# A change to a kernel

A Trainium2 kernel in raw Bass. Each change is traced through the code before it is run; then its result is given, and at the end why.

## The inputs

From the reference program:

~~~python
D_MODEL = 1024
BATCH = 1
SEQ = 256
DEPTH = 4
CHUNK = 64
N_MIXERS = 3
HEAD_DIM = 64
N_HEADS = D_MODEL // HEAD_DIM
D_FF = -(-8 * D_MODEL // (3 * 256)) * 256
RMS_EPS = 1e-6
ROPE_THETA = 10000.0
RW_DECAY_LORA = max(32, int(round(1.8 * D_MODEL ** 0.5 / 32)) * 32)
RW_AAA_LORA = max(32, int(round(1.8 * D_MODEL ** 0.5 / 32)) * 32)
RW_MV_LORA = max(32, int(round(1.3 * D_MODEL ** 0.5 / 32)) * 32)
RW_GATE_LORA = max(32, int(round(0.6 * D_MODEL ** 0.8 / 32)) * 32)
RW_GN_EPS = HEAD_DIM * 1e-5
SB_QBLOCK = 128
DS_TOPK_MAX = 256
DS_IDX_HEADS = 8
DS_IDX_DIM = 64
DS_QBLOCK = CHUNK
DS_IN_WIDTH = 3 * D_MODEL + DS_IDX_HEADS * DS_IDX_DIM + DS_IDX_DIM + DS_IDX_HEADS
N_RWKV = (DEPTH + 2) // 3
N_SB = (DEPTH + 1) // 3
N_DSA = DEPTH // 3
DEPTH_2 = 2
N_HEADS_A = 8
N_HEADS_B = 8
D_A = N_HEADS_A * HEAD_DIM
D_B = N_HEADS_B * HEAD_DIM
D_MIX = D_A + D_B
D_IN = 4 * D_A + 4 * D_B
DILATED_PATTERNS = ((128, 1), (512, 4), (2048, 16))
MOBA_BLOCK = 256
def setup_inputs(seed=0):
    out = dict(first_inputs(seed))
    for name, value in second_inputs(seed + 1).items():
        if name != "x":
            out[name + "_2"] = value
    return out
def setup_inputs(seed=0):
    import zlib
    import numpy as np
    out = dict(_drawn_inputs(seed))
    spreads = {}
    factors = {'norm_mix': 2.905,
     'norm_ffn': 3.805,
     'rw_w1': 8.0,
     'rw_w2': 8.0,
     'rw_a0': 3.064,
     'rw_v0': 8.0,
     'rw_v1': 3.494,
     'rw_v2': 3.455,
     'rw_k_k': 5.496,
     'rw_k_a': 3.096,
     'rw_ln_w': 7.155,
     'rw_ln_b': 6.515,
     'ds_q_norm': 8.0,
     'ds_k_norm': 8.0,
     'pre_norm_gain_2': 3.163,
     'post_norm_gain_2': 19.067,
     'b_ada_2': 3.278}
    for name, (base, spread) in spreads.items():
        noise = np.random.default_rng([zlib.crc32(name.encode()), seed]).standard_normal(out[name].shape)
        drawn = base * np.exp(spread * noise) if base else spread * noise
        out[name] = jnp.asarray(drawn.astype(out[name].dtype))
    for name, factor in factors.items():
        out[name] = (out[name] * factor).astype(out[name].dtype)
    return out
~~~

## The kernel

This version passes the check below. Parts that the changes do not touch are left out, as marked.

~~~python
from contextlib import ExitStack
import numpy as np
import concourse.bass as bass
from concourse import mybir
ALU = mybir.AluOpType
ACT = mybir.ActivationFunctionType
F32 = mybir.dt.float32
F32R = mybir.dt.float32r
I32 = mybir.dt.int32
AX_X = mybir.AxisListType.X
P = 128
D = 1024
S = 256
KD = D // P
# ... lines 15 to 81 left out
    off, at = {}, 0
# ... lines 83 to 86 left out
class Book:
# ... lines 88 to 91 left out
    def up(self, name, *keys):
        self.n[name] += 1
        for k in keys:
            self.value[name, k] = self.n[name]
        return self.sems[name], 1
    def now(self, name):
        return self.sems[name], self.n[name]
    def mark(self, name, key):
        self.value[name, key] = self.n[name]
    def at(self, name, key):
        return self.sems[name], 1 if self.rehearsal else self.value[name, key]
# ... lines 103 to 105 left out
def build(nc, A, out_ap, OFF, NCONST):
    ctx = ExitStack()
    with ctx:
# ... lines 109 to 112 left out
        X = sb("X", [P, KD, S])
# ... lines 114 to 118 left out
        BUF = {}
        with ExitStack() as over:
            H_, X_ = (over.enter_context(nc.sbuf_tensor(n_, [P, 2, 2048], F32R)) for n_ in ("HH", "XH"))
            E_ = over.enter_context(nc.sbuf_tensor("XE", [P, 2, 14 * 256], F32R))
        HH, HL, XH, XL, XHe, XLe = (t[:, i, :] for t in (H_, X_, E_) for i in range(2))
        for i in (2, 3, 11, 14, 0, 1, 4, 5, 6, 7, 8, 9, 10, 12, 13):
            BUF[i] = sb(f"B{i}", [P, 2048])
        rstd = sb("rstd", [P, S])
# ... lines 127 to 130 left out
        small = sb("small", [P, 128])
# ... lines 132 to 138 left out
        book = Book({n: sem(f"s_{n}") for n in ("unit", "mm", "hi", "act", "lo", "dve", "pool")})
        up, at, mark = book.up, book.at, book.mark
# ... lines 141 to 150 left out
        def FM(i):
            return BUF[i][:, :].rearrange("p (k t) -> p k t", k=KD)
        def TM(i):
            return BUF[i][:, :].rearrange("p (j c) -> p j c", j=2)
        def two(ap):
            return ap.rearrange("p (k t) -> p k t", k=2)
# ... lines 157 to 166 left out
        def FR(t):
            return t[:, :].rearrange("p (k t) -> p k t", t=S)
# ... lines 169 to 249 left out
        def PS(*key):
            return PSB[bank_of[key]]
        def bank(e, key, *free):
            i = cur["first"] + cur["bank"] % (8 - cur["first"])
            cur["bank"] += 1
            for ev in bank_free.get(i, ()):
                e.wait_ge(*at(*ev))
            bank_free[i], bank_of[key] = free, i
            return PSB[i]
# ... lines 259 to 283 left out
        def barrier(e, me, name, others=("mm", "unit", "act", "dve", "pool")):
            mark(me, name)
            if me == "mm":
                mark("unit", name)
            for o in others:
                if o != me and not (me == "mm" and o == "unit"):
                    e.wait_ge(*at(o, name))
# ... lines 291 to 301 left out
            e.wait_ge(book.sems["lo"], u + 1)
# ... lines 303 to 315 left out
        def fm_block(e, key, kt, src, ready, *free):
            o = bank(e, key, *free)
            for k0, kn, u in next_units(kt):
                fm_unit(e, key, o, kt, k0, kn, u, src, ready)
# ... lines 320 to 322 left out
                e.wait_ge(book.sems["lo"], u + 1)
# ... lines 324 to 337 left out
                e.wait_ge(book.sems["lo"], u + 1)
# ... lines 339 to 356 left out
        def hi(e, count=2):
            for u in range(cur["hi"], min(cur["hi"] + count, len(units))):
                j, k0, kn = units[u]
                e.wait_ge(s_raw[j % RAW], landed[j])
                if u >= UNITS:
                    e.wait_ge(book.sems["unit"], u - UNITS + 1)
                e.activation(wh[:, u % UNITS, 0:kn * 256], raw[:, j % RAW, k0 * 256:(k0 + kn) * 256], ACT.Copy).then_inc(*up("hi"))
                cur["hi"] = u + 1
        def lo(e, count=2):
            for u in range(cur["lo"], min(cur["lo"] + count, len(units))):
                j, k0, kn = units[u]
                e.wait_ge(book.sems["hi"], u + 1)
                e.wait_ge(s_raw[j % RAW], landed[j])
                if u >= UNITS:
                    e.wait_ge(book.sems["unit"], u - UNITS + 1)
                e.tensor_tensor(wl[:, u % UNITS, 0:kn * 256], raw[:, j % RAW, k0 * 256:(k0 + kn) * 256],
                                wh[:, u % UNITS, 0:kn * 256].bitcast(F32), ALU.subtract).then_inc(*up("lo"))
                cur["lo"] = u + 1
# ... lines 375 to 402 left out
        def col(name, k, a=0):
            c = COL[name] + a * KD + k
            return cols[:, c:c + 1]
# ... lines 406 to 410 left out
        rb = rstd[:, :].unsqueeze(1).to_broadcast([P, 2, S])
# ... lines 412 to 415 left out
        ident = C("ident")
# ... lines 417 to 505 left out
                        e.wait_ge(book.sems["lo"], last_unit[j - RAW] + 1)
# ... lines 507 to 515 left out
        def pe_rms(e, key, sq, tag, fresh=None):
            o = bank(e, key, ("act", (key, "ln")))
            if tag is None:
                for k in range(KD):
                    e.wait_ge(*at("act", ("sq", fresh, k // 2)))
                    i = e.matmul(o[:, 0:S], C("ones1024"), sq[:, k, :], start=k == 0, stop=k == KD - 1, skip_group_check=True)
            else:
                e.wait_ge(*at("pool", ("sq", tag, 2)))
                for k in (0, 1, 6, 7):
                    if k == 6:
                        e.wait_ge(*at("act", ("sq", tag, 3)))
                    i = e.matmul(o[:, 0:S], C("ones1024"), SQ[:, k, :], start=k == 0, stop=k == 7, skip_group_check=True)
            i.then_inc(*up("mm", key))
# ... lines 529 to 604 left out
        def pe_rwkv(e, layer, n):
            h, sq = FM(0), FM(6)
# ... lines 607 to 659 left out
            V, pTM, bTM, kTM = TM(2), TM(3), TM(1), TM(8)
# ... lines 661 to 798 left out
                    product(o, j, par, Tt, tile_of(Lk, j, par), True).then_inc(*up("mm", ("u", n, 2 * j, par)))
# ... lines 800 to 905 left out
        def pe_stickbreak(e, layer):
# ... lines 907 to 911 left out
            q_, k_, V = FM(1), FM(4), TM(5)
            h = parts_of(HH, HL)
            sp_, at_ = sb_pairs(BUF[0]), sb_pairs(BUF[8])
            def block(name, g):
                ready = [[("dve", ("xl", "f", layer - 1, k // 2))] for k in range(KD)] if (name, g) == ("q", 0) else None
                if name == "v":
                    tm_block(e, ("sb", "v", g), h, None, ("dve", ("sb", "v", g)))
                else:
                    fm_block(e, ("sb", name, g), KD, h, ready, ("dve", ("sb", name, g)))
# ... lines 921 to 1004 left out
        def pe_softmax_attn(e, L, q_, k_, V):
# ... lines 1006 to 1019 left out
            def values(p_):
                o = bank(e, (L, "pv", p_), ("act", (L, "pv", p_)))
                for hh in (2 * p_, 2 * p_ + 1):
                    rows_ = slice(64 * (hh % 2), 64 * (hh % 2) + 64)
                    e.wait_ge(*at("act", (L, "pT", hh)))
                    e.matmul(o[rows_, 0:256], V[:, 0, hh * HD:hh * HD + HD], pT[hh % 5][:, 0:256], start=True, stop=False, skip_group_check=True)
                    i = e.matmul(o[rows_, 128:256], V[:, 1, hh * HD:hh * HD + HD], pT[hh % 5][:, 256:384], start=False, stop=True, skip_group_check=True)
# ... lines 1027 to 1041 left out
        def pe_rope(e, key, xs, rot, m, *ready):
            o = bank(e, key, ("dve", key))
            for ev in ready:
# ... lines 1045 to 1065 stand in the diff
                    i = e.matmul(o[:, S + 8 * jj:S + 8 * jj + 8], hf[:, k, jj * P:jj * P + P], wk[:, k, 128:136],
# ... lines 1067 to 1076 stand in the diff
                    e.wait_ge(*at("act", ("ds", "sq " + name, 3)))
                    e.matmul(o[:, :], C("bavg"), sq[:, 2 * g:2 * g + 2, :], start=True, stop=True,
                             skip_group_check=True).then_inc(*up("mm", ("ds", "avg " + name, g)))
            def rope(name, dst, g):
                pe_rope(e, ("ds", "rope " + name, g), dst[:, 2 * g:2 * g + 2, :], "rot1", 2, ("dve", ("ds", "norm " + name, g)))
            block("q", 0)
            e.wait_ge(*at("pool", ("ds", "rope ki")))
            for e_ in range(8):
                rows_ = slice(64 * (e_ % 2), 64 * (e_ % 2) + 64)
                o = bank(e, ("ds", "idx", e_), ("act", ("ds", "relu", e_)))
                e.matmul(o[:, 0:128], qi[rows_, e_ // 2, 0:128], ki[rows_, 0, 0:128], start=True, stop=True, skip_group_check=True)
                e.matmul(o[:, 128:384], qi[rows_, e_ // 2, 128:256], ki[rows_, 0, :], start=True, stop=True,
# ... lines 1089 to 1093 left out
            for i in range(1, 4):
                block("k", i)
                rope("q", q_, i - 1)
# ... lines 1097 to 1104 left out
            barrier(e, "mm", ("ds", 1))
            pe_softmax_attn(e, "ds", q_, k_, V)
            barrier(e, "mm", ("ds", 2))
            pe_out_proj(e, layer, parts_of(XH, XL), [[("dve", ("ol", layer, k // 2))] for k in range(KD)])
            pe_mod(e, 11)
        def pe_hybrid(e, layer):
            L = ("hy", layer)
            q_, k_, V = FM(1), FM(4), TM(5)
# ... lines 1113 to 1121 left out
            def block(name, g, engine="dve"):
                first = (name, g) == ("q", 0)
                (tm_block if name == "v" else fm_block_8)(e, (L, name, g), h, [[("dve", (L, "hl", k))] for k in range(KD)] if first else None,
                                                          (engine, (L, name, g)))
# ... lines 1126 to 1231 left out
        def act_rstd(e, key):
            e.wait_ge(*at("mm", key))
            e.activation(rstd[:, :], PSB[bank_of[key]][:, 0:S], ACT.Ln, bias=bias_eps).then_inc(*up("act", (key, "ln")))
            e.wait_ge(*at("act", (key, "ln")))
            e.activation(rstd[:, :], rstd[:, :], ACT.Exp, scale=-0.5).then_inc(*up("act", (key, "rstd")))
        def act_square(e, tag, src, g, *ready):
            for ev in ready:
                e.wait_ge(*at(*ev))
            e.activation(SQ[:, 2 * g:2 * g + 2, :], src[:, 2 * g:2 * g + 2, :], ACT.Square).then_inc(*up("act", ("sq", tag, g)))
        def act_split(e, src, hi_, key, done):
            e.wait_ge(*at("dve", key))
            e.activation(hi_, src, ACT.Copy).then_inc(*up("act", done))
        def act_add_x(e, tag, layer, gain):
            log_and_exp(e)
            key = "o" if tag == "o" else "d"
            for g in range(4):
                count = 6 if tag == "f" else 2
                hi(e, count if g < 3 else count - 2)
                if tag == "f" and g < 3:
                    e.wait_ge(*at("unit", ("d", layer, g)))
                    e.wait_ge(*(at("dve", ("d", layer, g - 2)) if g > 1 else at("dve", ("ac", layer, 9 + g))))
                    e.activation(two(BUF[6][:, (g % 2) * 512:(g % 2) * 512 + 512]), twin(("d", layer, g))[1], ACT.Copy).then_inc(*up("act", ("d rest", layer, g)))
                if gain is not None:
                    name, a = gain
                    e.wait_ge(*at("dve", (key, layer, g)))
                    for k in (2 * g, 2 * g + 1):
                        e.activation(FR(HH)[:, k, :], X[:, k, :], ACT.Copy, scale=col(name, k, a)).then_inc(*up("act", ("xh", tag, layer, k)))
                act_square(e, (tag, layer), X, g, ("dve", (key, layer, g)))
            if gain is not None:
                hi(e)
# ... lines 1262 to 1279 left out
        def act_ada(e, t):
# ... lines 1281 to 1283 left out
            e.activation(ada_rows, PS("ada", t)[:, 0:P], ACT.Copy).then_inc(*up("act", ("ada", t)))
        def act_ffn(e, layer):
            barrier(e, "act", ("ffn", layer))
            sil = [BUF[6][:, 0:512], BUF[6][:, 512:1024]]
            act_ = [BUF[6][:, 1024:1536], BUF[6][:, 1536:2048]]
            def rest(key, i, dst):
                e.wait_ge(*at("unit", (key, layer, i)))
                e.activation(two(dst), twin((key, layer, i))[1], ACT.Copy).then_inc(*up("act", (key + " rest", layer, i)))
            def rounded(i):
                act_split(e, act_[i % 2], hs(2 * i, 2)[0], ("ac", layer, i), ("hh", layer, i))
            for i in range(11):
                hi(e)
                if i == 0:
                    act_rstd(e, ("rms f", layer))
# ... lines 1298 to 1309 left out
                if i >= 2:
                    e.wait_ge(*at("dve", ("hl", layer, i - 2)))
                rest("u", i, act_[i % 2])
# ... lines 1313 to 1319 stand in the diff
                act_rstd(e, ("rms w", n))
            R_, k_, v_, cum, a_, vmix, kk, sq = FM(4), FM(5), FM(13), FM(7), FM(8), FM(14), FM(9), FM(6)
            def rounded(m, hi_, g, *free):
# ... lines 1323 to 1325 left out
                e.activation(pair(hi_, g), mix_slot(g), ACT.Copy).then_inc(*up("act", ("xmh", n, m, g)))
# ... lines 1327 to 1329 left out
            def evac(m, g, dst):
                e.wait_ge(*at("unit", ("full", n, m, g)))
                i = e.activation(dst[:, 2 * g:2 * g + 2, :], two(PS("full", n, m, g)[:, :]), ACT.Copy)
                if m == 1:
                    e.wait_ge(*at("mm", ("g", n)))
                    for u in range(2):
                        i = e.activation(kk[:, 2 * g + u, :], PS("full", n, m, g)[:, u * S:u * S + S], ACT.Copy, scale=col("rw_k_k", 2 * g + u, n))
                i.then_inc(*up("act", ("full", n, m, g)))
            def sigmoids(key, g, bias, dst, a):
# ... lines 1339 to 1341 left out
                e.activation(dst[:, 2 * g + 1, :], o[:, S:2 * S], ACT.Sigmoid, bias=col(bias, 2 * g + 1, a)).then_inc(*up("act", (key, n, g)))
            for g in range(4):
                e.wait_ge(*at("dve", ("h", n, 2 * g + 1)))
                e.activation(d[:, 2 * g:2 * g + 2, 0:1], h[:, 2 * g:2 * g + 2, 0:1], ACT.Copy, scale=-1.0).then_inc(*up("act", ("d0", n, g)))
                if n == 0:
                    e.activation(X[:, 2 * g:2 * g + 2, :], two(PS("x", g)[:, :]), ACT.Copy).then_inc(*up("act", ("x", g)))
# ... lines 1348 to 1353 left out
            e.activation(lor[64:128, :], PS("wa", n)[64:128, 0:S], ACT.Copy).then_inc(*up("act", ("wa", n)))
# ... lines 1355 to 1362 left out
            def key_squares(g):
                e.wait_ge(*at("act", ("full", n, 1, g)))
                e.activation(sq[:, 2 * g:2 * g + 2, :], kk[:, 2 * g:2 * g + 2, :], ACT.Square).then_inc(*up("act", ("kksq", n, g)))
            def key_norm(g):
                x = sq[:, 2 * g:2 * g + 2, :]
                e.wait_ge(*at("mm", ("kn", n, g)))
                e.activation(x, two(PS("kn", n, g)[:, :]), ACT.Relu, scale=2.0 ** 20, bias=bias_max).then_inc(*up("act", ("kn", n, g)))
                e.wait_ge(*at("act", ("kn", n, g)))
                e.activation(x, x, ACT.Ln, bias=bias_least).then_inc(*up("act", ("rn1", n, g)))
            def key_norm_exp(hf):
                x = sq[:, 4 * hf:4 * hf + 4, :]
                e.wait_ge(*at("act", ("rn1", n, 2 * hf + 1)))
                e.activation(x, x, ACT.Exp, scale=-0.5, bias=bias10).then_inc(*up("act", ("rn", n, hf)))
# ... lines 1376 to 1382 left out
            e.activation(W, cum, ACT.Exp, scale=-edec).then_inc(*up("act", ("W", n)))
            hi(e)
            e.wait_ge(*at("act", ("W", n)))
            e.activation(Wi, cum, ACT.Exp, scale=edec).then_inc(*up("act", ("Wi", n)))
# ... lines 1387 to 1419 left out
            term, V = FM(4), TM(2)
# ... lines 1421 to 1539 left out
        def act_stickbreak(e, layer):
            barrier(e, "act", ("sb", 0))
            mark("act", ("tables", "sb"))
            O = FM(6)
            ex, at_ = sb_pairs(BUF[7]), sb_pairs(BUF[8])
            def softened(g):
# ... lines 1546 to 1548 left out
                for r in range(2):
                    e.wait_ge(*at("act", ("sb", "abs", 2 * g + r)))
                    e.activation(ex[r], ex[r], ACT.Exp, scale=-1.0).then_inc(*up("act", ("sb", "e", 2 * g + r)))
# ... lines 1552 to 1558 left out
            def rounded(g):
                e.wait_ge(*at("dve", ("sb", "o", 2 * g + 1)))
                e.activation(pair(XH, g), O[:, 2 * g:2 * g + 2, :], ACT.Copy).then_inc(*up("act", ("oh", layer, g)))
# ... lines 1562 to 1565 left out
            e.activation(mask_n, BUF[12][:, 0:256].rearrange("p (u c) -> p u c", u=2), ACT.Copy).then_inc(*up("act", ("sb", "mask")))
# ... lines 1567 to 1589 left out
        def act_softmax_attn(e, L, O):
            lg, pr, pT = ([BUF[b][:, i * 384:(i + 1) * 384] for i in range(5)] for b in (0, 7, 8))
            for i in range(16 + 5):
                if i >= 5 and (i - 5) % 2:
                    p_ = (i - 5) // 2
                    e.wait_ge(*at("mm", (L, "pv", p_)))
                    e.activation(O[:, p_, :], PS(L, "pv", p_)[:, 0:256], ACT.Copy).then_inc(*up("act", (L, "pv", p_)))
                if 0 <= i - 1 < 16:
# ... lines 1598 to 1602 left out
                    e.activation(pr[s_][:, 0:128], lg[s_][:, 0:128], ACT.Exp, scale=0.125, bias=NM[s_][:, 0:1], accum_out=SM[s_][:, 0:1])
                    e.activation(pr[s_][:, 128:384], lg[s_][:, 128:384], ACT.Exp, scale=0.125, bias=NM[s_][:, 1:2],
                                 accum_out=SM[s_][:, 1:2]).then_inc(*up("act", (L, "exp", hh)))
                if 0 <= i - 3 < 16:
# ... lines 1607 to 1610 left out
                    e.activation(pT[hh % 5], PS(L, "tr", hh)[:, 0:384], ACT.Copy).then_inc(*up("act", (L, "pT", hh)))
                if L == "ds" and i % 4 == 0 and 4 <= i < 16:
                    act_ada(e, 7 + i // 4)
            e.wait_ge(*at("act", (L, "pv", 7)))
# ... lines 1615 to 1642 stand in the diff
                        e.wait_ge(*at("dve", ("ds", "norm q", 3)))
                    e.wait_ge(*at("mm", ("ds", "avg " + name, g)))
                    e.activation(rn[:, 2 * g:2 * g + 2, :], two(PS("ds", "avg " + name, g)[:, :]), ACT.Ln,
                                 bias=bias_eps).then_inc(*up("act", ("ds", "ln " + name, g)))
                for g in range(4):
# ... lines 1648 to 1659 stand in the diff
                    e.wait_ge(*at("dve", ("ds", "score", e_ - 2)))
                e.wait_ge(*at("mm", ("ds", "idx", e_)))
                e.activation(relu[e_ % 2], PS("ds", "idx", e_)[:, 0:384], ACT.Relu).then_inc(*up("act", ("ds", "relu", e_)))
            for i in range(1, 4):
                block("q", i, q_, FM(11))
            block("k", 0, k_, FM(7))
            norm("q")
            for i in range(1, 4):
                block("k", i, k_, FM(7))
# ... lines 1669 to 1672 left out
            barrier(e, "act", ("ds", 1))
            act_softmax_attn(e, "ds", O)
            barrier(e, "act", ("ds", 2))
            for g in range(4):
                e.activation(pair(XH, g), O[:, 2 * g:2 * g + 2, :], ACT.Copy).then_inc(*up("act", ("oh", layer, g)))
            act_ada(e, 11)
            act_add_x(e, "o", layer, ("norm_ffn", layer))
        def act_hybrid(e, layer):
            L = ("hy", layer)
            V, O, G, y, hf = TM(5), FM(6), FM(10), FM(1), FM(7)
            lg, pr, pT = ([BUF[b][:, s_ * 768:s_ * 768 + 768].rearrange("p (u x) -> p u x", u=2) for s_ in range(2)] for b in (0, 7, 8))
            act_rstd(e, (L, "rms"))
            for k in range(KD):
                e.wait_ge(*at("dve", (L, "h", k)))
                e.activation(FR(HH)[:, k, :], hf[:, k, :], ACT.Identity, bias=mod[:, layer, k:k + 1]).then_inc(*up("act", (L, "hh", k)))
            mark("act", ("tables", L))
            def value_block(g):
                e.wait_ge(*at("unit", (L, "v", g)))
                e.activation(V[:, :, g * 256:g * 256 + 256], PS(L, "v", g)[:, :].rearrange("p (j c) -> p j c", j=2), ACT.Copy).then_inc(*up("act", (L, "v", g)))
            def block(name, g, dst, f=ACT.Copy):
                e.wait_ge(*at("unit", (L, name, g)))
                e.activation(dst[:, 2 * g:2 * g + 2, :], two(PS(L, name, g)[:, :]), f).then_inc(*up("act", (L, name, g)))
# ... lines 1695 to 1705 left out
            def turned(p):
                if p >= 2:
                    e.wait_ge(*at("mm", (L, "pv", p - 2)))
                for u in range(2):
                    e.wait_ge(*at("mm", (L, "tr", p, u)))
                    e.activation(pT[p % 2][:, u, :], PS(L, "tr", p, u)[:, 0:384], ACT.Copy).then_inc(*up("act", (L, "pT", p, u)))
            def out(p):
                e.wait_ge(*at("mm", (L, "pv", p)))
                e.activation(O[:, p, :], PS(L, "pv", p)[:, 0:256], ACT.Copy).then_inc(*up("act", (L, "pv", p)))
# ... lines 1715 to 1856 left out
        def dve_lora(e, n, *parts):
            for m in parts:
# ... lines 1859 to 1865 left out
                e.tensor_tensor(down[:, :, c], down[:, :, c], down_mixed[:, :, c], ALU.subtract).then_inc(*up("dve", ("lora", n, m)))
        def dve_lora_tail(e, n):
# ... lines 1868 to 1873 left out
            e.tensor_tensor(tail[:, :, 0:w], tail[:, :, 0:w], tail[:, :, w:2 * w], ALU.subtract).then_inc(*up("dve", ("lora tail", n)))
        def dve_lo_part(e, x, pair_hl, ev, done):
            hi_, lo_ = pair_hl
            e.wait_ge(*at(*ev))
            e.tensor_tensor(lo_, x, hi_.bitcast(F32), ALU.subtract).then_inc(*up("dve", done))
        def dve_add_x(e, tag, layer, gain):
            key = "o" if tag == "o" else "d"
            for g in range(4):
                count = 6 if tag == "f" else 2
                lo(e, count if g < 3 else count - 2)
                xs = X[:, 2 * g:2 * g + 2, :]
                if tag == "f" and g < 3:
                    e.wait_ge(*at("act", ("d rest", layer, g)))
                    e.tensor_tensor(xs, xs, twin((key, layer, g))[0], ALU.add).then_inc(*up("dve", ("d sum", layer, g)))
                    e.wait_ge(*at("dve", ("d sum", layer, g)))
                    e.tensor_tensor(xs, xs, two(BUF[6][:, (g % 2) * 512:(g % 2) * 512 + 512]), ALU.add).then_inc(*up("dve", (key, layer, g)))
                else:
                    e.wait_ge(*at("unit", (key, layer, g)))
                    e.tensor_tensor(xs, xs, two(PS(key, layer, g)[:, :]), ALU.add).then_inc(*up("dve", (key, layer, g)))
                if gain is not None:
                    name, a = gain
                    for k in (2 * g, 2 * g + 1):
                        e.wait_ge(*at("act", ("xh", tag, layer, k)))
                        i = e.scalar_tensor_tensor(out=FR(HL)[:, k, :], in0=X[:, k, :], scalar=col(name, k, a), in1=FR(HH)[:, k, :].bitcast(F32),
                                                   op0=ALU.mult, op1=ALU.subtract)
                    i.then_inc(*up("dve", ("xl", tag, layer, g)))
            if gain is not None:
                lo(e)
        def dve_ffn(e, layer):
            barrier(e, "dve", ("ffn", layer))
# ... lines 1904 to 1907 left out
            for i in range(11):
                sl, ac = sil[i % 2], act_[i % 2]
                lo(e)
                if i == 0:
                    e.wait_ge(*at("act", (("rms f", layer), "rstd")))
                e.wait_ge(*at("act", ("g rest", layer, i)))
                e.tensor_tensor(two(sl), two(sl), twin(("g", layer, i))[0], ALU.add).then_inc(*up("dve", ("g", layer, i)))
                e.wait_ge(*at("dve", ("g", layer, i)))
                e.tensor_tensor(two(sl), two(sl), rb, ALU.mult).then_inc(*up("dve", ("sl", layer, i)))
# ... lines 1917 to 1930 left out
                e.tensor_tensor(two(sl), two(sl), rb, ALU.mult).then_inc(*up("dve", ("sr", layer, i)))
                e.wait_ge(*at("act", ("u rest", layer, i)))
                e.tensor_tensor(two(ac), two(ac), twin(("u", layer, i))[0], ALU.add).then_inc(*up("dve", ("u", layer, i)))
                e.wait_ge(*at("dve", ("u", layer, i)))
                e.tensor_tensor(ac, sl, ac, ALU.mult).then_inc(*up("dve", ("ac", layer, i)))
# ... lines 1936 to 1942 stand in the diff
            c_b = COL["b_ada_2"] + 4 * t
            e.tensor_tensor(mod[:, l_, a_:a_ + 4], PS("mod", t)[:, 0:4], cols[:, c_b:c_b + 4], ALU.add).then_inc(*up("dve", ("mod", t)))
        def dve_rwkv(e, layer, n):
            h, d = FM(0), FM(1)
            R_, k_, cum, a_, vmix, kk = FM(4), FM(5), FM(7), FM(8), FM(14), FM(9)
# ... lines 1948 to 1950 left out
            e.wait_ge(*at("act", (("rms w", n), "rstd")))
            for k in range(KD):
                src = X[:, k, :] if n else PS("x", k // 2)[:, (k % 2) * S:(k % 2) * S + S]
                e.scalar_tensor_tensor(out=h[:, k, :], in0=src, scalar=col("norm_mix", k, layer), in1=rstd[:, :],
# ... lines 1955 to 1957 left out
            for g in range(4):
                c = slice(2 * g, 2 * g + 2)
                e.wait_ge(*at("dve", ("h", n, 2 * g + 1)))
                e.tensor_tensor(d[:, c, 1:S], h[:, c, 0:S - 1], h[:, c, 1:S], ALU.subtract).then_inc(*up("dve", ("step", n, g)))
# ... lines 1962 to 1979 left out
            def new_key(g):
# ... lines 1981 to 1989 left out
                e.tensor_tensor(k_[:, c, :], k_[:, c, :], mix_slot(g), ALU.mult).then_inc(*up("dve", ("k2", n, g)))
# ... lines 1991 to 2008 left out
            def key_decay(hf):
                c = slice(4 * hf, 4 * hf + 4)
                e.wait_ge(*at("dve", ("k2", n, 2 * hf + 1)))
                e.tensor_tensor(Wi[:, c, :], k_[:, c, :], Wi[:, c, :], ALU.mult).then_inc(*up("dve", ("K", n, hf)))
# ... lines 2013 to 2187 left out
        def dve_stickbreak(e, layer):
            barrier(e, "dve", ("sb", 0))
            mark("dve", ("tables", "sb"))
            q_, k_, V, O = FM(1), FM(4), TM(5), FM(6)
            ex, sp_ = sb_pairs(BUF[7]), sb_pairs(BUF[0])
            rt = small[:, 96:98]
            def block(name, g):
                dst, scale = (q_, 0.125) if name == "q" else (k_, 1.0)
                e.wait_ge(*at("unit", ("sb", name, g)))
                e.scalar_tensor_tensor(out=dst[:, 2 * g:2 * g + 2, :], in0=two(PS("sb", name, g)[:, :]), scalar=scale, in1=rb,
                                       op0=ALU.mult, op1=ALU.mult).then_inc(*up("dve", ("sb", name, g)))
            def value_block(g):
                e.wait_ge(*at("unit", ("sb", "v", g)))
                o = PS("sb", "v", g)
                e.tensor_scalar(V[:, 0, g * 256:g * 256 + 256], o[:, 0:S], rt[:, 0:1], None, ALU.mult)
                e.tensor_scalar(V[:, 1, g * 256:g * 256 + 256], o[:, S:2 * S], rt[:, 1:2], None, ALU.mult).then_inc(*up("dve", ("sb", "v", g)))
# ... lines 2204 to 2215 left out
            e.wait_ge(*at("act", (("rms s", 0), "rstd")))
# ... lines 2217 to 2219 left out
            e.wait_ge(*at("mm", ("sb", "rt")))
            e.tensor_copy(rt.unsqueeze(2), PS("sb", "rt")[:, 0:2 * P].rearrange("p (j c) -> p j c", j=2)[:, :, 0:1]).then_inc(*up("dve", ("sb", "rt")))
            lo(e)
            e.wait_ge(*at("dve", ("sb", "rt")))
# ... lines 2224 to 2272 left out
        def dve_rope(e, key, slot, sin, m, *free):
            tw = FM(12)[:, 2 * slot:2 * slot + m, :]
            e.wait_ge(*at("mm", key))
            for ev in free:
# ... lines 2277 to 2291 stand in the diff
                e.wait_ge(*at("act", (L, "hh", k)))
                e.scalar_tensor_tensor(out=FR(HL)[:, k, :], in0=hf[:, k, :], scalar=mod[:, layer, k:k + 1], in1=FR(HH)[:, k, :].bitcast(F32),
                                       op0=ALU.add, op1=ALU.subtract).then_inc(*up("dve", (L, "hl", k)))
            e.wait_ge(*at("act", ((L, "rms"), "rstd")))
            for k in range(KD):
                e.scalar_tensor_tensor(out=hf[:, k, :], in0=X[:, k, :], scalar=gp[:, k:k + 1], in1=rstd[:, :],
                                       op0=ALU.mult, op1=ALU.mult).then_inc(*up("dve", (L, "h", k)))
                if k:
                    rest(k - 1)
            rest(7)
# ... lines 2302 to 2309 stand in the diff
            work, dsb, top = BUF[10][:, 1152:1536], BUF[10][:, 1536:1920], small[:, 80:88]
            rn = FM(14)
            ropes = []
            def rope(name, g, m=2):
                key = ("ds", "rope " + name, g) if g is not None else ("ds", "rope " + name)
# ... lines 2315 to 2317 left out
            def norm(name, dst):
                gcol = cols[:, COL[f"ds_{name}_norm"]:COL[f"ds_{name}_norm"] + 1]
                for g in range(4):
                    e.wait_ge(*at("act", ("ds", "rn " + name, g)))
                    e.wait_ge(*at("act", ("ds", "sq " + name, 3)))
                    e.scalar_tensor_tensor(out=dst[:, 2 * g:2 * g + 2, :], in0=dst[:, 2 * g:2 * g + 2, :], scalar=gcol, in1=rn[:, 2 * g:2 * g + 2, :],
                                           op0=ALU.mult, op1=ALU.mult).then_inc(*up("dve", ("ds", "norm " + name, g)))
            def topk(a, z, r0, r1):
# ... lines 2326 to 2329 left out
                    e.wait_ge(*now("dve"))
                    e.match_replace(dst[:, a:z], top, src[:, a:z], GONE).then_inc(*up("dve"))
# ... lines 2332 to 2344 stand in the diff
                for j, a, z in ((0, 0, 128), (1, 128, 384)):
                    e.wait_ge(*now("dve"))
                    e.scalar_tensor_tensor(out=score[:, a:z], in0=r_[:, a:z], scalar=wi[:, j, e_:e_ + 1], in1=score[:, a:z], op0=ALU.mult,
                                           op1=ALU.add).then_inc(*up("dve", *([("ds", "score", e_)] if j else [])))
            e.wait_ge(*now("dve"))
# ... lines 2350 to 2363 stand in the diff
            norm("k", k_)
            for g in range(2):
# ... lines 2366 to 2369 left out
            barrier(e, "dve", ("ds", 1))
            dve_softmax_attn(e, "ds", lambda hh: dsb)
            barrier(e, "dve", ("ds", 2))
            dve_out_split(e, layer, O)
            dve_add_x(e, "o", layer, ("norm_ffn", layer))
            dve_mod(e, 11)
        def dve_hybrid(e, layer):
            L = ("hy", layer)
            q_, k_, O, G, y = FM(1), FM(4), FM(6), FM(10), FM(1)
# ... lines 2379 to 2388 left out
            def block(name, g, dst, slot):
                o = two(PS(L, name, g)[:, :])
                e.wait_ge(*at("unit", (L, name, g)))
                e.tensor_tensor(FM(12)[:, 2 * slot:2 * slot + 2, :], o, angles(sin2), ALU.mult).then_inc(*up("dve", (L, "sin " + name, g)))
                e.tensor_tensor(dst[:, 2 * g:2 * g + 2, :], o, angles(cos2), ALU.mult).then_inc(*up("dve", (L, name, g)))
            def rope(name, g, dst):
# ... lines 2395 to 2398 left out
                e.tensor_tensor(x, x, two(PS(*key)[:, :]), ALU.add).then_inc(*up("dve", key))
# ... lines 2400 to 2494 left out
            e.wait_ge(*at("act", ((L, "rms y"), "rstd")))
# ... lines 2496 to 2500 left out
            for g in range(4):
                if g < 3:
                    y_normed(g + 1)
                xs = X[:, 2 * g:2 * g + 2, :]
                e.wait_ge(*at("dve", (L, "yn", g)))
                e.tensor_tensor(xs, xs, y[:, 2 * g:2 * g + 2, :], ALU.add).then_inc(*up("dve", ("y", layer, g)))
# ... lines 2507 to 2519 left out
        def pool_square(e, tag):
            for g in (1, 2):
                e.wait_ge(*at("act", ("sq", tag, g)))
                e.wait_ge(*at("act", ("sq", tag, 0)) if g == 1 else at("pool", ("sq", tag, 1)))
                e.tensor_tensor(SQ[:, 0:2, :], SQ[:, 0:2, :], SQ[:, 2 * g:2 * g + 2, :], ALU.add).then_inc(*up("pool", ("sq", tag, g)))
        def pool_ffn(e, layer):
            barrier(e, "pool", ("ffn", layer))
# ... lines 2527 to 2534 left out
            pool_square(e, ("o", layer))
        def pool_stickbreak(e, layer):
# ... lines 2537 to 2548 stand in the diff
            tw = FM(12)[:, 2 * slot:2 * slot + m, :]
            e.wait_ge(*at("mm", key))
            e.tensor_tensor(xs, xs, cos.unsqueeze(1).to_broadcast([P, m, S]), ALU.mult).then_inc(*up("pool"))
            e.wait_ge(*now("pool"))
            e.wait_ge(*at("dve", key))
# ... lines 2554 to 2560 stand in the diff
            ki = BUF[8][:, 1024:1280].rearrange("p (k t) -> p k t", k=1)
# ... lines 2562 to 2568 stand in the diff
            for name, dst in (("q", q_), ("k", k_)):
                for g in range(4):
                    e.wait_ge(*at("dve", ("ds", "norm " + name, g)))
                    pool_rope(e, ("ds", "rope " + name, g), dst[:, 2 * g:2 * g + 2, :], cos1, 2)
            barrier(e, "pool", ("ds", 1))
            barrier(e, "pool", ("ds", 2))
            pool_square(e, ("o", layer))
        def pool_hybrid(e, layer):
            L = ("hy", layer)
            mark("pool", ("tables", L))
# ... lines 2579 to 2598 left out
        block = ctx.enter_context(nc.Block())
# ... lines 2600 to 2634 left out
~~~

## The check

Each version is built for the chip and then run in the instruction-level simulator with its race detector on. The run must end, and the outputs must be finite and agree with the reference within bounds. A version can fail by a data race, a semaphore race, a deadlock, NaN or inf, wrong values, a read of memory that it has not written, or a refusal by the build. The simulator fills memory that was never written with NaN and refuses most reads of bytes that still belong to an earlier tile.

## Change 1, to the kernel above

~~~diff
--- before.py
+++ after.py
@@ -1045,21 +1045,27 @@
                 e.wait_ge(*at(*ev))
             e.matmul(o[:, 0:m * S], C(rot), xs, start=True, stop=True, skip_group_check=True).then_inc(*up("mm", key))
         def pe_dsa(e, layer):
-            barrier(e, "mm", ("ds", 0))
+            mark("mm", ("ds", 0))
+            mark("unit", ("ds", 0))
             hf, q_, k_, V = FM(0), FM(1), FM(4), TM(5)
             qi = BUF[8][:, 0:1024].rearrange("p (k t) -> p k t", k=4)
             ki = BUF[8][:, 1024:1280].rearrange("p (k t) -> p k t", k=1)
-            pe_rms(e, ("rms d", 0), None, ("f", layer - 1))
             mark("mm", ("tables", "ds"))
             mark("unit", ("tables", "ds"))
             h = parts_of(HH, HL)
-            for g in range(2):
-                fm_block(e, ("ds", "qi", g), KD, h, [[("pool" if k % 2 else "dve", ("ds", "hl", k))] for k in range(KD)] if g == 0 else None,
-                         ("act", ("ds", "qi", g)))
+            fm_block(e, ("ds", "qi", 0), KD, h, [[("dve", ("xl", "f", layer - 1, k // 2))] for k in range(KD)], ("dve", ("ds", "qi", 0)))
+            pe_rms(e, ("rms d", 0), None, ("f", layer - 1))
+            fm_block(e, ("ds", "qi", 1), KD, h, None, ("dve", ("ds", "qi", 1)))
+            o = bank(e, ("ds", "rt"), ("dve", ("ds", "rt")))
+            e.wait_ge(*at("act", (("rms d", 0), "rstd")))
+            for j in range(2):
+                i = e.transpose(o[:, j * P:j * P + P], rstd[:, j * P:j * P + P], ident)
+            i.then_inc(*up("mm", ("ds", "rt")))
             j, r = raw_piece(e)
             wk = r[:, 0:136 * KD].rearrange("p (k n) -> p k n", k=KD)
-            o = bank(e, ("ds", "ki"), ("act", ("ds", "wi")))
+            o = bank(e, ("ds", "ki"), ("act", ("ds", "wi")), ("dve", ("ds", "ki")))
             for k in range(KD):
+                e.wait_ge(*at("act", ("ds", "h", k)))
                 e.matmul(o[:, 0:S], wk[:, k, 0:128], hf[:, k, :], start=k == 0, stop=k == KD - 1, skip_group_check=True)
             for jj in range(2):
                 for k in range(KD):
@@ -1067,10 +1073,10 @@
                                  start=k == 0, stop=k == KD - 1, skip_group_check=True)
             i.then_inc(*up("mm", ("ds", "ki"), ("raw", j)))
             for g in range(2):
-                pe_rope(e, ("ds", "rope qi", g), qi[:, 2 * g:2 * g + 2, :], "rot1", 2, ("act", ("ds", "wi")))
-            pe_rope(e, ("ds", "rope ki"), ki[:, 0:1, :], "rot1", 1)
+                pe_rope(e, ("ds", "rope qi", g), qi[:, 2 * g:2 * g + 2, :], "rot1", 2, ("dve", ("ds", "qi", g)))
+            pe_rope(e, ("ds", "rope ki"), ki[:, 0:1, :], "rot1", 1, ("dve", ("ds", "ki")))
             def block(name, i):
-                fm_block(e, ("ds", name, i), KD, h, None, ("act", ("ds", name, i)))
+                fm_block(e, ("ds", name, i), KD, h, None, ("dve", ("ds", name, i)))
             def norm(name, sq):
                 for g in range(4):
                     o = bank(e, ("ds", "avg " + name, g), ("act", ("ds", "ln " + name, g)))
@@ -1313,7 +1319,7 @@
             rounded(10)
             if layer == 0:
                 act_angles(e)
-            act_add_x(e, "f", layer, ("norm_mix", 1) if layer == 0 else None)
+            act_add_x(e, "f", layer, ("norm_mix", layer + 1) if layer < 2 else None)
         def act_rwkv(e, layer, n):
             h, d = FM(0), FM(1)
             if n:
@@ -1615,28 +1621,24 @@
         def act_dsa(e, layer):
             barrier(e, "act", ("ds", 0))
             hf, q_, k_, V, O = FM(0), FM(1), FM(4), TM(5), FM(6)
+            for k in range(KD):
+                e.activation(hf[:, k, :], X[:, k, :], ACT.Copy, scale=col("norm_mix", k, 2)).then_inc(*up("act", ("ds", "h", k)))
             act_rstd(e, ("rms d", 0))
-            for k in range(KD):
-                act_split(e, hf[:, k, :], FR(HH)[:, k, :], ("ds", "h", k), ("ds", "hh", k))
-            hi(e)
             mark("act", ("tables", "ds"))
-            qi = BUF[8][:, 0:1024].rearrange("p (k t) -> p k t", k=4)
-            ki = BUF[8][:, 1024:1280]
+            rt, rtw = small[:, 96:98], small[:, 98:100]
             wi = small[:, 64:80].rearrange("p (j e) -> p j e", j=2)
             relu = [BUF[10][:, 384:768], BUF[10][:, 768:1152]]
             rn = FM(14)
-            def block(name, i, dst, sq=None):
+            def block(name, i, dst, sq):
                 hi(e)
-                e.wait_ge(*at("unit", ("ds", name, i)))
-                xs = dst[:, 2 * i:2 * i + 2, :]
-                e.activation(xs, two(PS("ds", name, i)[:, :]), ACT.Copy).then_inc(*up("act", ("ds", name, i)))
-                if sq is not None:
-                    e.wait_ge(*at("act", ("ds", name, i)))
-                    e.activation(sq[:, 2 * i:2 * i + 2, :], xs, ACT.Square).then_inc(*up("act", ("ds", "sq " + name, i)))
+                e.wait_ge(*at("dve", ("ds", name, i)))
+                e.activation(sq[:, 2 * i:2 * i + 2, :], dst[:, 2 * i:2 * i + 2, :], ACT.Square).then_inc(*up("act", ("ds", "sq " + name, i)))
             def values(i):
                 hi(e)
                 e.wait_ge(*at("unit", ("ds", "v", i)))
-                e.activation(V[:, :, i * 256:i * 256 + 256], PS("ds", "v", i)[:, :].rearrange("p (j c) -> p j c", j=2), ACT.Copy).then_inc(*up("act", ("ds", "v", i)))
+                for j in range(2):
+                    q = e.activation(V[:, j, i * 256:i * 256 + 256], PS("ds", "v", i)[:, j * S:j * S + S], ACT.Copy, scale=rt[:, j:j + 1])
+                q.then_inc(*up("act", ("ds", "v", i)))
             def norm(name):
                 for g in range(4):
                     if name == "k":
@@ -1648,12 +1650,14 @@
                     e.wait_ge(*at("act", ("ds", "ln " + name, g)))
                     e.activation(rn[:, 2 * g:2 * g + 2, :], rn[:, 2 * g:2 * g + 2, :], ACT.Exp,
                                  scale=-0.5).then_inc(*up("act", ("ds", "rn " + name, g)))
-            for g in range(2):
-                block("qi", g, qi)
+            hi(e)
+            hi(e)
             e.wait_ge(*at("mm", ("ds", "ki")))
+            e.wait_ge(*at("dve", ("ds", "rtw")))
             o = PS("ds", "ki")
-            e.activation(ki, o[:, 0:S], ACT.Copy).then_inc(*up("act", ("ds", "ki")))
-            e.activation(wi, o[:, S:S + 16].rearrange("p (j e) -> p j e", j=2), ACT.Copy, scale=float(8 ** -0.5 * 64 ** -0.5)).then_inc(*up("act", ("ds", "wi")))
+            for j in range(2):
+                q = e.activation(wi[:, j, :], o[:, S + 8 * j:S + 8 * j + 8], ACT.Copy, scale=rtw[:, j:j + 1])
+            q.then_inc(*up("act", ("ds", "wi")))
             block("q", 0, q_, FM(11))
             for e_ in range(8):
                 if e_ >= 2:
@@ -1936,7 +1940,7 @@
             rest(10)
             if layer == 1:
                 dve_mod(e, 7)
-            dve_add_x(e, "f", layer, ("norm_mix", 1) if layer == 0 else None)
+            dve_add_x(e, "f", layer, ("norm_mix", layer + 1) if layer < 2 else None)
         def dve_mod(e, t):
             e.wait_ge(*at("mm", ("mod", t)))
             l_, a_ = t // 6, 4 * (t % 6)
@@ -2277,15 +2281,6 @@
                 e.wait_ge(*at(*ev))
             e.tensor_tensor(tw, PSB[bank_of[key]][:, 0:m * S].rearrange("p (k t) -> p k t", k=m),
                             sin.unsqueeze(1).to_broadcast([P, m, S]), ALU.mult).then_inc(*up("dve", key))
-        def dve_norm_input(e):
-            hf = FM(0)
-            e.wait_ge(*at("act", (("rms d", 0), "rstd")))
-            for k in range(KD):
-                e.scalar_tensor_tensor(out=hf[:, k, :], in0=X[:, k, :], scalar=col("norm_mix", k, 2), in1=rstd[:, :],
-                                       op0=ALU.mult, op1=ALU.mult).then_inc(*up("dve", ("ds", "h", k)))
-                if k % 2 == 0:
-                    e.wait_ge(*at("dve", ("ds", "h", k)))
-                    dve_lo_part(e, hf[:, k, :], (FR(HH)[:, k, :], FR(HL)[:, k, :]), ("act", ("ds", "hh", k)), ("ds", "hl", k))
         def dve_modulated_input(e, L, layer):
             hf = FM(7)
             def rest(k):
@@ -2302,8 +2297,10 @@
         def dve_dsa(e, layer):
             barrier(e, "dve", ("ds", 0))
             q_, k_, O = FM(1), FM(4), FM(6)
-            dve_norm_input(e)
             mark("dve", ("tables", "ds"))
+            qi = BUF[8][:, 0:1024].rearrange("p (k t) -> p k t", k=4)
+            ki = BUF[8][:, 1024:1280]
+            rt, rtw = small[:, 96:98], small[:, 98:100]
             sin1, vis = BUF[9][:, 256:512], BUF[9][:, 512:896]
             wi = small[:, 64:80].rearrange("p (j e) -> p j e", j=2)
             score, relu = BUF[10][:, 0:384], [BUF[10][:, 384:768], BUF[10][:, 768:1152]]
@@ -2332,13 +2329,26 @@
                 if r1 == 8:
                     e.wait_ge(*now("dve"))
                     e.tensor_scalar(dsb[:, a:z], score[:, a:z], -2e38, NEG, ALU.is_gt, ALU.mult).then_inc(*up("dve"))
-            lo(e, 6)
+            def block(name, g, dst):
+                e.wait_ge(*at("unit", ("ds", name, g)))
+                e.tensor_tensor(dst[:, 2 * g:2 * g + 2, :], two(PS("ds", name, g)[:, :]), rb, ALU.mult).then_inc(*up("dve", ("ds", name, g)))
+            lo(e)
+            e.wait_ge(*at("act", (("rms d", 0), "rstd")))
+            block("qi", 0, qi)
+            block("qi", 1, qi)
+            e.wait_ge(*at("mm", ("ds", "rt")))
+            e.tensor_copy(rt.unsqueeze(2), PS("ds", "rt")[:, 0:2 * P].rearrange("p (j c) -> p j c", j=2)[:, :, 0:1]).then_inc(*up("dve", ("ds", "rt")))
+            e.wait_ge(*at("dve", ("ds", "rt")))
+            e.tensor_scalar(rtw, rt, float(8 ** -0.5 * 64 ** -0.5), None, ALU.mult).then_inc(*up("dve", ("ds", "rtw")))
+            lo(e)
+            e.wait_ge(*at("mm", ("ds", "ki")))
+            e.tensor_tensor(ki, PS("ds", "ki")[:, 0:S], rstd[:, :], ALU.mult).then_inc(*up("dve", ("ds", "ki")))
             e.wait_ge(s_tab, 48)
             rope("qi", 0)
             rope("qi", 1)
             rope("ki", None, 1)
             e.memset(score, 0.0).then_inc(*up("dve"))
-            lo(e)
+            block("q", 0, q_)
             for e_ in range(8):
                 r_ = relu[e_ % 2]
                 e.wait_ge(*at("act", ("ds", "relu", e_)))
@@ -2350,14 +2360,19 @@
             e.tensor_tensor(score, score, vis, ALU.add).then_inc(*up("dve"))
             lo(e)
             topk(0, 128, 0, 8)
+            block("q", 1, q_)
             lo(e)
             topk(128, 384, 0, 4)
+            block("q", 2, q_)
             lo(e)
             topk(128, 384, 4, 8)
-            lo(e)
+            block("q", 3, q_)
+            lo(e)
+            block("k", 0, k_)
             norm("q", q_)
             for g in range(3):
                 lo(e)
+                block("k", g + 1, k_)
                 rope("q", g)
             lo(e)
             rope("q", 3)
@@ -2537,12 +2552,6 @@
             barrier(e, "pool", ("sb", 0))
             mark("pool", ("tables", "sb"))
             pool_square(e, ("o", layer))
-        def pool_lo_parts(e):
-            hf = FM(0)
-            for k in range(1, KD, 2):
-                e.wait_ge(*at("dve", ("ds", "h", k)))
-                e.wait_ge(*at("act", ("ds", "hh", k)))
-                e.tensor_tensor(FR(HL)[:, k, :], hf[:, k, :], FR(HH)[:, k, :].bitcast(F32), ALU.subtract).then_inc(*up("pool", ("ds", "hl", k)))
         def pool_rope(e, key, xs, cos, m):
             slot = cur["rope"] % 4
             cur["rope"] += 1
@@ -2554,7 +2563,6 @@
             e.tensor_tensor(xs, xs, tw, ALU.add).then_inc(*up("pool", key))
         def pool_dsa(e, layer):
             barrier(e, "pool", ("ds", 0))
-            pool_lo_parts(e)
             mark("pool", ("tables", "ds"))
             q_, k_ = FM(1), FM(4)
             qi = BUF[8][:, 0:1024].rearrange("p (k t) -> p k t", k=4)
@@ -2562,7 +2570,6 @@
             cos1 = BUF[9][:, 0:256]
             e.wait_ge(s_tab, 48)
             cur["rope"] = 0
-            e.wait_ge(*at("act", ("ds", "wi")))
             for g in range(2):
                 pool_rope(e, ("ds", "rope qi", g), qi[:, 2 * g:2 * g + 2, :], cos1, 2)
             pool_rope(e, ("ds", "rope ki"), ki[:, 0:1, :], cos1, 1)
~~~

### Trace

1. Hunks, in order.
- `pe_dsa`: the entry barrier becomes two marks. qi 0 is issued before the rms matmul on HH/HL. A new bank `("ds","rt")` receives transposes of `rstd`. The ki bank gets a second release. qi, q and k banks are released by dve.
- `act_add_x` / `dve_add_x`, tag "f": gain is now given for layer 1 too.
- `act_dsa`: hf = X·gain, block copies removed, V scaled by `rt`, wi scaled by `rtw`, two bare `hi(e)`.
- `dve_dsa`: `dve_norm_input` is gone. `block`, rt, rtw and ki are added, and the `lo` calls are rearranged.
- Pool: lo parts and the wait on wi are removed.

2. Arithmetic. HH+HL now hold X·gain for `col("norm_mix", k, 2)`, with no rstd. Each use needs rstd once. qi, q and k get `rb` in `block`. ki gets `rstd[:, :]`. V is token-major and gets `rt[:, j:j+1]`. wi is token-major and gets `rtw`, rt times the old constant. Every consumer has exactly one factor, so the values agree.

3. Does PE need the removed barrier? It writes only PSUM, through `bank`, which waits on each bank's releases. Its first SBUF reads are HH/HL, covered by `("xl","f",layer-1,k//2)`, and that dve instruction itself waited on `("xh",...)`. The rms matmul keeps its waits on the squares. The hf reads have `at("act", ("ds","h",k))`. The transposes wait on `"rstd"`. All closed.

4. Do act's new HH writes at layer 1 hit data the down blocks still read? Layer 0 already runs the same `act_add_x` with a gain after the same ffn, with the same buffers. The ffn reads of HH are its gate and up products, whose last evacuation comes before the `("d",layer,g)` events. No new conflict shows.

5. New names. `rt` is written by `tensor_copy` after `at("mm",("ds","rt"))`. `rtw` follows with a wait on rt. Act waits on `("ds","rtw")`, a later dve count, before wi, so `values` on the same queue also sees rt. `small[:, 98:100]` is next to wi at 64:80 and top at 80:88 with no overlap; other users of `small` are left out.

6. ki and qi. PE rope waits on `("dve",("ds","qi",g))` and `("dve",("ds","ki"))`. Pool's removed wait on wi is replaced by `e.wait_ge(*at("mm", key))` in `pool_rope`, and that matmul follows the dve write. Ordered.

7. The ki bank. Act reads `o[:, S+8*j:...]` and dve reads `PS("ds","ki")[:, 0:S]`. Both follow the same mm event, and nothing orders the two. The Trainium skill counts two engines on one bank and quadrant as a collision, read against read included. The bytes are disjoint and both are reads, so an address-based race check has no write to report. This stays a possible fault.

8. Are the low halves still produced in time? One block of kt=8 uses two units, since default `lo` and `hi` issue two and the 22-tile down block gets count 6. Let R be the units issued ahead when the "f" loop ends. That loop issues 6+6+6+4 = 22 of the 24 down units, so two must already be there.

9. Act's `hi` count, old: `hi(e)` 2, qi 0 4, qi 1 6, q 0 8, q 1–3 14, k 0 16, k 1–3 22; four `values` give 30. New: the gain tail 2, two bare calls 6, q 0 8, then the same. Total 30 in both, which is the 28 units of 14 blocks plus 2 ahead.

10. Dve's `lo` count, old: `lo(e, 6)` 6, after memset 8, then four calls to 16, three in the loop to 22, before rope q 3 24. New: gain tail 2, `lo(e)` 4, second `lo(e)` 6; the call after memset became `block("q", 0, q_)`, so still 6. Then 8, 10, 12, 14, loop 16, 18, 20, before rope q 3 22. The new version is one block short of the old from memset onwards.

11. Does each new wait have its units? qi 0 and qi 1 need 4, have 4. q 0 needs 6, has 6. q 1 needs 8, has 8. q 3 needs 12, has 12. k 0 needs 14, has 14. k 1 needs 16, has 16. k 3 needs 20, has 20. These waits all clear, with no slack beyond R. At `norm("k", k_)`, R aside, only v 0 is covered. PE's order of v blocks and k averages is left out.

12. Does the shortage get repaid? Dve lines after `norm("k", k_)`, the softmax helper and `dve_out_split` are left out but unchanged. In `dve_add_x(e, "o", ...)` the calls are `lo(e,2)` three times and `lo(e,0)` at g=3, before `e.wait_ge(*at("unit", (key, layer, g)))`. The o blocks need 8 units and these calls give 6, so 2 must be ahead: a total of 30 on entry. Before the `("ds",1)` barrier the old version could not pass the 30 units that the printed `hi` calls supply, as `lo` waits on `book.sems["hi"]`. If the old total was 30, the new one is 28.

13. Following that to g=3: 28+6 = 34 low units issued, and o block 3 needs 36. PE stands at `e.wait_ge(book.sems["lo"], u + 1)`. Dve stands on the unit of o 3. The `lo(e)` that would release PE comes after the loop. That is a cycle, unless R is at least 2 or hidden calls gave a surplus.

14. Other cross-waits. Act's square of k 0 waits on dve k 0, which precedes dve's `norm("q")`. PE's k i, rope q i-1 order matches dve's loop. No cycle there.

15. Weighing. Values, new names and the removed barrier close on printed lines. The dropped `lo(e)` leaves dve one block behind a schedule whose `hi` side balances exactly, and the hang would come at the DSA output projection, or earlier at the k norm. The surplus cannot be fully counted from the printed lines. The unordered reads of the ki bank rank second. The forecast is a deadlock, with moderate confidence.

Verdict before the run: it deadlocks (chance of passing: 46 in 100).

### Result

The version failed with a data race.

~~~text
PsumBankConflict: PSUM bank conflict (core 0): DVE READ(ps0) and the earlier Activation READ(ps0) both use PSUM bank 1, partitions 0-31, and nothing orders them: the earlier instruction is Activation instruction #615 and engine DVE is only synchronized with Activation instructions through #613.
Prior Instruction I-17699 : ACT Activation out=[dt.float32@small_set+72:[[128, 128], [1, 8]]] in=[dt.float32@ps0_set+776:[[1024, 128], [1, 8]], 0, dt.float32@small_set+99:[[128, 128], [1, 1]], 0] func=ActivationFunctionType.Copy  update:S[s_act]++1
Current Instruction I-21560 : DVE TensorTensor wait:S[s_mm]>=213 out=[dt.float32@B8_set+1024:[[2048, 128], [1, 256]]] in=[dt.float32@ps0_set+512:[[1024, 128], [1, 256]], dt.float32@rstd_set:[[256, 128], [1, 256]]] op=AluOpType.mult  update:S[s_dve]++1
~~~

## Trying a fix

Step 7 found this. Activation #615 is its `wi` copy for j = 1 (`small` 72, `ps0` 776); the DVE read at `ps0` 512 is its `ki` product. Both sit in bank 1, and DVE's wait reaches only #613. DVE must wait for `("ds", "wi")`.

~~~diff
--- before.py
+++ after.py
@@ -2343,4 +2343,5 @@
             lo(e)
             e.wait_ge(*at("mm", ("ds", "ki")))
+            e.wait_ge(*at("act", ("ds", "wi")))
             e.tensor_tensor(ki, PS("ds", "ki")[:, 0:S], rstd[:, :], ALU.mult).then_inc(*up("dve", ("ds", "ki")))
             e.wait_ge(s_tab, 48)
~~~

The new wait counts the second `wi` copy, so both ScalarE reads finish before the `ki` product. It makes no cycle: `wi` needs the `ki` matmuls and `rtw`, and `rtw` precedes the new wait on DVE. The other new banks have one reader engine each. The main risk is the `lo` shortage of steps 10 to 13, which the race may have hidden; the left-out calls decide whether there is enough surplus. Chance of passing: 71 in 100.

The patched version passed the check.

The run confirms that the wait closes the reported pair and that no deadlock was hidden behind it; the patched version was not run on a chip. The patch cures the fault, since DVE now reads the bank after both ACT reads. ACT could wait on `("dve", ("ds", "ki"))` instead; that version was not run.

## Why change 1 failed

The deciding rule is bank and quadrant, not bytes: the Trainium skill's PSUM page says that a ScalarE read and a VectorE read of one bank and quadrant collide even on disjoint columns. It reports error 1004 and mostly wrong data for colliding reads, so a chip is harmed when they overlap in time. Before the change, ACT read both parts of `("ds", "ki")` in one queue.

The trace in hindsight. Step 7 found the exact pair and the chip rule, then played it down with "The bytes are disjoint and both are reads, so an address-based race check has no write to report." That the checker goes by address was assumed; the message shows that it goes by bank and partitions. Step 15 then ranked the pair second.

Step 15's forecast of a deadlock was false. The count in step 10 is right: over the printed calls after the "f" loop, DVE issues 22 low units by `rope("q", 3)`, against 24 before. But steps 12 and 13 reach a cycle only under conditions, "If the old total was 30" and "unless R is at least 2 or hidden calls gave a surplus", which no printed line settles, and step 15 forecast the hang all the same. The patched version has the same `lo` and `hi` calls and ran to its end, so the predicted cycle does not occur there. A certain lack of order deserved first place over a cycle that needed an unknown count.

To carry over. When a change lets two engines access one PSUM bank and quadrant, as when it moves one of several reads of a bank to another engine, check that semaphores order the two accesses, directly or through other engines. Disjoint columns and read-only access do not excuse the pair.
